# Rework of the main loop's cross-engine handshake, the split first load, and the move of denominator work to GpSimd and ScalarE

A Trainium2 kernel in Tile, reviewed for correctness before it was run.

## The reference

~~~python
import numpy as np
def setup_inputs():
    return {
        "x": np.random.randn(8192, 8192).astype(np.float32),
        "y": np.random.randn(8192, 8192).astype(np.float32),
    }
def reference(x: np.ndarray, y: np.ndarray) -> np.ndarray:
    x_norm = np.linalg.norm(x, axis=1, keepdims=True)
    y_norm = np.linalg.norm(y, axis=1, keepdims=True)
    return np.sum(x * y, axis=1) / (x_norm.squeeze() * y_norm.squeeze() + 1e-8)
import numpy as _np_drawn
_drawn = setup_inputs
def setup_inputs():
    _np_drawn.random.seed(166764961)
    return _drawn()
~~~

## The kernel before

This version passed the check below.

~~~python
from contextlib import ExitStack
import concourse.bass as bass
import concourse.tile as tile
from concourse import bass_utils, mybir
from concourse._compat import with_exitstack
FP32 = mybir.dt.float32
U8 = mybir.dt.uint8
ALU = mybir.AluOpType
ACTF = mybir.ActivationFunctionType
AX = mybir.AxisListType
EPS = 1e-8
XX, YY, XY = 0, 1, 2
def first_load_and_last_wait(nc):
    blocks = nc.m.functions[0].blocks
    body = next(b for b in blocks if any(i.opcode == "DMACopy" for i in b.instructions))
    load = next(i for i in body.instructions if i.opcode == "DMACopy")
    assert not load.sync_info.on_wait
    opening = blocks[0]
    head = list(opening.instructions)
    at = 1 + next(n for n, i in enumerate(head)
                  if i.opcode == "ISA" and i.engine == load.engine)
    body.instructions = [i for i in body.instructions if i.name != load.name]
    opening.instructions = head[:at] + [load] + head[at:]
    closing = blocks[-1]
    for b in blocks:
        waits = [i for i in b.instructions
                 if i.sync_info and any(
                     "stored" in (w.ant_name or "") for w in i.sync_info.on_wait)]
        if waits:
            b.instructions = [i for i in b.instructions if i.name not in {w.name for w in waits}]
            closing.instructions = waits + list(closing.instructions)
class Queue:
    def __init__(self, engine, sem):
        self.engine, self.sem, self.count, self.seen = engine, sem, 0, {}
    def wait(self, *marks):
        need = {}
        for sem, n in marks:
            if self.seen.get(id(sem), 0) < n:
                need[id(sem)] = (sem, max(n, need.get(id(sem), (sem, 0))[1]))
        for key, (sem, n) in need.items():
            self.engine.wait_ge(sem, n)
            self.seen[key] = n
    def done(self, ins):
        ins.then_inc(self.sem, 1)
        self.count += 1
        return self.sem, self.count
@with_exitstack
def kernel_body(
    ctx: ExitStack,
    tc: tile.TileContext,
    x: bass.AP,
    y: bass.AP,
    out: bass.AP,
):
    nc = tc.nc
    nc.at_finalize(first_load_and_last_wait)
    P = nc.NUM_PARTITIONS
    n_rows, K = x.shape
    nt = n_rows // P
    NB, SLOTS = 4, 3
    G = (nt - NB) // 2
    R = G // SLOTS
    SIDE, BANK, VJUNK = 4096, 512, 3072
    CUT = 2 * K - SIDE
    xg = x[0:G * 2 * P, :].rearrange("(r a p j) k -> r a p (j k)", a=SLOTS, p=P, j=2)
    yg = y[0:G * 2 * P, :].rearrange("(r a p j) k -> r a p (j k)", a=SLOTS, p=P, j=2)
    xv = x.rearrange("(t p) k -> t p k", p=P)
    yv = y.rearrange("(t p) k -> t p k", p=P)
    PIECES = [
        [("x", 8192, "A"), ("y", 8192, "A")],
        [("x", 8192, "A"), ("y", 8192, "A")],
        [("x", 8192, "A"), ("y", 4736, "A"), ("y", 3456, "A")],
        [("x", 3968, "A"), ("y", 3200, "A"), ("x", 2176, "A"), ("y", 640, "V"),
         ("y", 1024, "A"), ("y", 1280, "A"), ("x", 896, "A"), ("y", 896, "A"),
         ("x", 768, "A"), ("y", 384, "A"), ("y", 384, "A"), ("x", 384, "V"),
         ("y", 384, "A")],
    ]
    sb = ctx.enter_context(tc.tile_pool(name="sb", bufs=1))
    ps = ctx.enter_context(tc.tile_pool(name="ps", bufs=1, space=bass.MemoryType.PSUM))
    slots = [sb.tile([P, 2 * K], FP32, name=f"slot{s}") for s in range(SLOTS)]
    side = ps.tile([P, SIDE], FP32, name="side")
    junk = sb.tile([P, K], U8, name="junk")
    vjunk = sb.tile([P, VJUNK], U8, name="vjunk")
    gsum = sb.tile([P, 3, R, 2 * SLOTS], FP32, name="gsum")
    gnorm = sb.tile([P, 2, 2 * G], FP32, name="gnorm")
    gden = sb.tile([P, 2 * G], FP32, name="gden")
    part = sb.tile([P, 1], FP32, name="part")
    bsum = sb.tile([P, 3, NB], FP32, name="bsum")
    bnorm = sb.tile([P, 2, NB], FP32, name="bnorm")
    bden = sb.tile([P, NB], FP32, name="bden")
    base = sb.tile([P, 3], FP32, name="base")
    fin = sb.tile([P, 1], FP32, name="fin")
    ident = sb.tile([P, P], FP32, name="ident")
    dummy = sb.tile([P, 1], FP32, name="dummy")
    orow = sb.tile([G, P, 2], FP32, name="orow")
    dots = sb.tile([NB, P], FP32, name="dots")
    orl = sb.tile([NB, P], FP32, name="orl")
    def sem(name):
        return tc.alloc_semaphore(name)
    landed = [sem(f"landed{s}") for s in range(SLOTS)]
    for_act, for_dve = sem("for_act"), sem("for_dve")
    squared, x_squared, y_squared, partial, used = (
        sem(n) for n in ("squared", "x_squared", "y_squared", "partial", "used"))
    act, dve, pe, pool = (
        Queue(e, sem(n)) for e, n in (
            (nc.scalar, "act"), (nc.vector, "dve"), (nc.tensor, "pe"), (nc.gpsimd, "pool")))
    sp = Queue(nc.sync, None)
    def take(engine, s, n=1):
        engine.wait_ge(s, n).then_inc(s, -n)
    def square(src, acc, into=junk):
        return nc.scalar.activation(out=into, in_=src, func=ACTF.Square, accum_out=acc)
    def dot(a, b, acc, into, init=0.0):
        return nc.vector.tensor_tensor_reduce(
            out=into, in0=a, in1=b, scale=1.0, scalar=init, op0=ALU.mult, op1=ALU.add,
            accum_out=acc)
    def load(src, m):
        return nc.sync.dma_start(out=slots[m % SLOTS], in_=src).then_inc(landed[m % SLOTS], 16)
    again = [*landed, for_act, for_dve, squared, x_squared, y_squared, partial]
    class Piece:
        def __init__(self, b, n):
            self.which, self.w, self.engine = PIECES[b][n]
            before = [q for q in PIECES[b][:n] if q[0] == self.which]
            self.i, a = len(before), sum(q[1] for q in before)
            half = slots[b % SLOTS]
            xs, ys = half[:, a:a + self.w], half[:, K + a:K + a + self.w]
            self.x, self.src = xs, xs if self.which == "x" else ys
            self.dram = (xv if self.which == "x" else yv)[nt - NB + b, :, a:a + self.w]
            self.mark = (again.pop() if again and b == NB - 1 else sem(f"piece{b}_{n}"), 16)
    pieces = [[Piece(b, n) for n in range(len(PIECES[b]))] for b in range(NB)]
    with tc.tile_critical():
        load(xg[0, 0], 0)
        load(yg[0, 0], 1)
        load(xg[0, 1], 2)
        with nc.sync.Fori(0, R - 1) as r:
            for m in range(SLOTS, 3 * SLOTS):
                g, src = m // 2, (yg if m % 2 else xg)
                take(nc.sync, used)
                load(src[r + g // SLOTS, g % SLOTS], m)
        for m in range(2 * G - 3, 2 * G):
            sp.wait((used, m - 2 * G + SLOTS + 1))
            g, src = m // 2, (yg if m % 2 else xg)
            load(src[g // SLOTS, g % SLOTS], m)
        with nc.tensor.Fori(0, R):
            for m in range(2 * SLOTS):
                take(nc.tensor, landed[m % SLOTS], 16)
                nc.tensor.sem_inc(for_act, 1)
                nc.tensor.sem_inc(for_dve, 1)
        nc.scalar.memzero(dummy).then_inc(squared, 1)
        take(nc.scalar, squared)
        nc.scalar.sqrt(out=dummy, in_=dummy).then_inc(squared, 1)
        take(nc.scalar, squared)
        with nc.scalar.Fori(0, R) as r:
            for m in range(2 * SLOTS):
                s, q, c = slots[m % SLOTS], (YY if m % 2 else XX), m // 2 * 2
                take(nc.scalar, for_act)
                for j in range(2):
                    square(s[:, j * K:(j + 1) * K], gsum[:, q, r, c + j:c + j + 1]).then_inc(
                        squared, 1)
                    take(nc.scalar, squared)
                nc.scalar.sem_inc(y_squared if m % 2 else x_squared, 1)
        with nc.vector.Fori(0, R) as r:
            for a in range(SLOTS):
                xt, yt, c = slots[2 * a % SLOTS], slots[(2 * a + 1) % SLOTS], 2 * a
                take(nc.vector, for_dve)
                nc.vector.tensor_copy(out=side, in_=xt[:, CUT:])
                take(nc.vector, for_dve)
                take(nc.vector, x_squared)
                dot(xt[:, K:CUT], yt[:, K:CUT], part, xt[:, K:CUT]).then_inc(partial, 1)
                dot(xt[:, 0:K], yt[:, 0:K], gsum[:, XY, r, c:c + 1], xt[:, 0:K]).then_inc(
                    used, 1)
                take(nc.vector, partial)
                dot(side, yt[:, CUT:], gsum[:, XY, r, c + 1:c + 2], side, part).then_inc(
                    partial, 1)
                take(nc.vector, partial)
                take(nc.vector, y_squared)
                nc.vector.sem_inc(used, 1)
        pool.done(nc.gpsimd.memset(ident, 0.0))
        pool.wait((pool.sem, 1))
        identity = pool.done(nc.gpsimd.affine_select(
            out=ident, in_=ident, compare_op=ALU.not_equal, fill=1.0, base=0,
            pattern=[[-1, P]], channel_multiplier=1))
        class Ring:
            def __init__(self, tile_, queue):
                self.tile, self.queue, self.at, self.live = tile_, queue, 0, []
            def room(self, w):
                if self.at + w > self.tile.shape[-1]:
                    self.at = 0
                a, self.at = self.at, self.at + w
                old = [k for k in self.live if k[0] < a + w and k[1] > a]
                self.live = [k for k in self.live if k not in old] + [(a, a + w, None)]
                self.queue.wait(*[k[2] for k in old])
                return self.tile[:, a:a + w]
            def done(self, ins):
                a, b, _ = self.live.pop()
                mark = self.queue.done(ins)
                self.live.append((a, b, mark))
                return mark
        manys = {}
        for b in range(NB):
            ny = sum(1 for q in pieces[b] if q.which == "y")
            if ny > 1:
                m = max(len(pieces[b]) - ny, ny - 1 if b == NB - 1 else ny)
                parts = sb.tile([P, 3, m], FP32, name=f"parts{b}")
                manys[b] = parts, pool.done(nc.gpsimd.memset(parts, 0.0))
        ring = {"A": Ring(junk, act), "V": Ring(vjunk, dve)}
        def reciprocal(norm, den, squared, dotted):
            dve.wait(squared, dotted)
            m = dve.done(nc.vector.tensor_mul(out=den, in0=norm[:, 0], in1=norm[:, 1]))
            dve.wait(m)
            m = dve.done(nc.vector.tensor_scalar_add(out=den, in0=den, scalar1=EPS))
            dve.wait(m)
            return dve.done(nc.vector.reciprocal(out=den, in_=den))
        def flat(t):
            return t.rearrange("p q r c -> p q (r c)")
        def take_slot(b):
            if b < SLOTS:
                sp.wait((used, SLOTS + 1 + b))
            else:
                sp.wait(*freed[b - SLOTS])
        freed = {}
        stores = []
        last = NB - 1
        for b in range(NB):
            parts, m_zero = bsum[:, :, b:b + 1], None
            if b in manys:
                parts, m_zero = manys[b]
            take_slot(b)
            for p in pieces[b]:
                nc.sync.dma_start(out=p.src, in_=p.dram).then_inc(p.mark[0], 16)
            marks = []
            xmarks = []
            for n, p in enumerate(pieces[b]):
                chained = b == last and n == len(pieces[b]) - 1
                if not chained:
                    acc = parts[:, XX if p.which == "x" else YY, p.i:p.i + 1]
                    xy, init = parts[:, XY, p.i:p.i + 1], 0.0
                else:
                    dve.wait(*marks)
                    m_base = dve.done(nc.vector.tensor_reduce(
                        out=base, in_=parts, axis=AX.X, op=ALU.add))
                    acc, xy, init = fin, bsum[:, XY, b:b + 1], base[:, XY:XY + 1]
                zero = [m_zero] if m_zero else []
                if p.engine == "A":
                    act.wait(p.mark, *zero)
                    mk = ring["A"].done(square(p.src, acc, ring["A"].room(p.w)))
                else:
                    dve.wait(p.mark, *zero)
                    mk = ring["V"].done(dot(p.src, p.src, acc, ring["V"].room(p.w)))
                marks.append(mk)
                if p.which == "x":
                    xmarks.append((p.mark, mk))
                else:
                    over = p.w > VJUNK
                    dve.wait(p.mark, *zero, *[q[0] for q in xmarks],
                             *([q[1] for q in xmarks] if over else []),
                             *([m_base] if chained else []))
                    if over:
                        mk_dot = dve.done(dot(p.x, p.src, xy, p.x, init))
                    else:
                        mk_dot = ring["V"].done(
                            dot(p.x, p.src, xy, ring["V"].room(p.w), init))
                    marks.append(mk_dot)
                if chained:
                    m_fin, m_dot = mk, marks[-1]
                if b == last and n == 4:
                    act.wait(m_sum)
                    m_norm = act.done(nc.scalar.activation(
                        out=bnorm[:, :, 0:last], in_=bsum[:, 0:2, 0:last], func=ACTF.Sqrt))
                    m_den = reciprocal(bnorm[:, :, 0:last], bden[:, 0:last], m_norm, m_sum)
            if b in manys and b != last:
                dve.wait(*marks)
                m_sum = dve.done(nc.vector.tensor_reduce(
                    out=bsum[:, :, b:b + 1], in_=parts, axis=AX.X, op=ALU.add))
            freed[b] = marks
            if b == 0:
                act.wait(*[k for k in marks if k[0] is act.sem])
                m_norm = act.done(nc.scalar.activation(
                    out=gnorm, in_=flat(gsum)[:, 0:2], func=ACTF.Sqrt))
                m_g = reciprocal(gnorm, gden, m_norm, marks[-1])
                dve.wait(m_g)
                m_g = dve.done(nc.vector.tensor_mul(
                    out=gden, in0=flat(gsum)[:, XY], in1=gden))
                rows = []
                for j in range(2):
                    t = side[0:G, j * BANK:j * BANK + P]
                    pe.wait(identity, m_g)
                    mk = pe.done(nc.tensor.transpose(
                        out=t, in_=gden[:, j:2 * G:2], identity=ident))
                    dve.wait(mk)
                    rows.append(dve.done(nc.vector.tensor_copy(out=orow[:, :, j], in_=t)))
                stored = (sem("stored_groups"), 16)
            if b == 2:
                act.wait(*rows)
                nc.scalar.dma_start(
                    out=out[0:G * 2 * P].rearrange("(g q) -> g q", q=2 * P),
                    in_=orow.rearrange("g p j -> g (p j)")).then_inc(stored[0], 16)
        psl = [side[0:NB, j * BANK:j * BANK + P] for j in range(2, 4)]
        act.wait(m_base)
        m_xn = act.done(nc.scalar.activation(
            out=bnorm[:, 0, last:], in_=base[:, XX:XX + 1], func=ACTF.Sqrt))
        act.wait(m_fin)
        m_yn = act.done(nc.scalar.activation(
            out=bnorm[:, 1, last:], in_=fin, func=ACTF.Sqrt, bias=base[:, YY:YY + 1]))
        pe.wait(identity, m_dot)
        m_xy = pe.done(nc.tensor.transpose(out=psl[0], in_=bsum[:, XY, :], identity=ident))
        act.wait(m_xy)
        m_dots = act.done(nc.scalar.copy(out=dots, in_=psl[0]))
        dve.wait(m_xn, m_yn)
        mk = dve.done(nc.vector.tensor_scalar(
            out=bden[:, last:], in0=bnorm[:, 1, last:], scalar1=bnorm[:, 0, last:],
            scalar2=EPS, op0=ALU.mult, op1=ALU.add))
        dve.wait(mk)
        mk = dve.done(nc.vector.reciprocal(out=bden[:, last:], in_=bden[:, last:]))
        pe.wait(m_den, mk)
        mk = pe.done(nc.tensor.transpose(out=psl[1], in_=bden, identity=ident))
        dve.wait(mk, m_dots)
        mk = dve.done(nc.vector.tensor_mul(out=orl, in0=psl[1], in1=dots))
        sp.wait(mk)
        stored_last = (sem("stored_last"), 16)
        nc.sync.dma_start(
            out=out.rearrange("(t p) -> t p", p=P)[nt - NB:, :], in_=orl).then_inc(
                stored_last[0], 16)
        sp.wait(stored, stored_last)
_INS = ['x', 'y']
_OUTS = [((8192,), 'float32')]
def kernel(**inputs):
    import numpy as _np
    import concourse.bacc as _bacc
    import concourse.tile as _tile
    from concourse import mybir as _mybir
    from concourse.bass_utils import run_bass_kernel_spmd as _run
    nc = _bacc.Bacc("TRN2", target_bir_lowering=False, num_devices=1)
    arrays, args = {}, []
    for name in _INS:
        a = _np.ascontiguousarray(inputs[name])
        if a.dtype.kind in "iu":
            a = a.astype(_np.int64)
        arrays[f"in_{name}_dram"] = a
        args.append(nc.dram_tensor(f"in_{name}_dram", a.shape, _mybir.dt.from_np(a.dtype), kind="ExternalInput").ap())
    for i, (shape, dtype) in enumerate(_OUTS):
        dt = _mybir.dt.from_np(_np.dtype(dtype))
        args.append(nc.dram_tensor(f"out_{i}_dram", shape, dt, kind="ExternalOutput").ap())
    with _tile.TileContext(nc) as tc:
        kernel_body(tc, *args)
    r = _run(nc, [arrays], core_ids=[0])
    got = tuple(r.results[0][f"out_{i}_dram"] for i in range(len(_OUTS)))
    return got[0]
~~~

## The change

The change shortens the start-up and removes stalls from the vector stream. The first x load is split into a 16-partition head and the rest, and both DMAs are hoisted into the opening block. In the main loop TensorE collects `x_squared`, `dotted` and `y_squared` and releases the y slot, so VectorE issues its three dots without stopping, and the middle partial sum goes to its own `gpart` column. The denominators of the groups and of tiles 0 to 2 and the final group product move to GpSimd and the groups' transposed rows are evacuated by ScalarE, leaving VectorE only the reciprocals there.

~~~diff
--- before.py
+++ after.py
@@ -12,16 +12,16 @@
 XX, YY, XY = 0, 1, 2
 def first_load_and_last_wait(nc):
     blocks = nc.m.functions[0].blocks
     body = next(b for b in blocks if any(i.opcode == "DMACopy" for i in b.instructions))
-    load = next(i for i in body.instructions if i.opcode == "DMACopy")
-    assert not load.sync_info.on_wait
+    loads = [i for i in body.instructions if i.opcode == "DMACopy"][:2]
+    assert not any(i.sync_info.on_wait for i in loads)
     opening = blocks[0]
     head = list(opening.instructions)
     at = 1 + next(n for n, i in enumerate(head)
-                  if i.opcode == "ISA" and i.engine == load.engine)
-    body.instructions = [i for i in body.instructions if i.name != load.name]
-    opening.instructions = head[:at] + [load] + head[at:]
+                  if i.opcode == "ISA" and i.engine == loads[0].engine)
+    body.instructions = [i for i in body.instructions if i.name not in {k.name for k in loads}]
+    opening.instructions = head[:at] + loads + head[at:]
     closing = blocks[-1]
     for b in blocks:
         waits = [i for i in b.instructions
                  if i.sync_info and any(
@@ -61,8 +61,9 @@
     G = (nt - NB) // 2
     R = G // SLOTS
     SIDE, BANK, VJUNK = 4096, 512, 3072
     CUT = 2 * K - SIDE
+    HEAD = 16
     xg = x[0:G * 2 * P, :].rearrange("(r a p j) k -> r a p (j k)", a=SLOTS, p=P, j=2)
     yg = y[0:G * 2 * P, :].rearrange("(r a p j) k -> r a p (j k)", a=SLOTS, p=P, j=2)
     xv = x.rearrange("(t p) k -> t p k", p=P)
     yv = y.rearrange("(t p) k -> t p k", p=P)
@@ -83,9 +84,9 @@
     vjunk = sb.tile([P, VJUNK], U8, name="vjunk")
     gsum = sb.tile([P, 3, R, 2 * SLOTS], FP32, name="gsum")
     gnorm = sb.tile([P, 2, 2 * G], FP32, name="gnorm")
     gden = sb.tile([P, 2 * G], FP32, name="gden")
-    part = sb.tile([P, 1], FP32, name="part")
+    gpart = sb.tile([P, R, SLOTS], FP32, name="gpart")
     bsum = sb.tile([P, 3, NB], FP32, name="bsum")
     bnorm = sb.tile([P, 2, NB], FP32, name="bnorm")
     bden = sb.tile([P, NB], FP32, name="bden")
     base = sb.tile([P, 3], FP32, name="base")
@@ -96,12 +97,13 @@
     dots = sb.tile([NB, P], FP32, name="dots")
     orl = sb.tile([NB, P], FP32, name="orl")
     def sem(name):
         return tc.alloc_semaphore(name)
+    first = sem("first")
     landed = [sem(f"landed{s}") for s in range(SLOTS)]
     for_act, for_dve = sem("for_act"), sem("for_dve")
-    squared, x_squared, y_squared, partial, used = (
-        sem(n) for n in ("squared", "x_squared", "y_squared", "partial", "used"))
+    squared, x_squared, y_squared, dotted, used = (
+        sem(n) for n in ("squared", "x_squared", "y_squared", "dotted", "used"))
     act, dve, pe, pool = (
         Queue(e, sem(n)) for e, n in (
             (nc.scalar, "act"), (nc.vector, "dve"), (nc.tensor, "pe"), (nc.gpsimd, "pool")))
     sp = Queue(nc.sync, None)
@@ -114,9 +116,9 @@
             out=into, in0=a, in1=b, scale=1.0, scalar=init, op0=ALU.mult, op1=ALU.add,
             accum_out=acc)
     def load(src, m):
         return nc.sync.dma_start(out=slots[m % SLOTS], in_=src).then_inc(landed[m % SLOTS], 16)
-    again = [*landed, for_act, for_dve, squared, x_squared, y_squared, partial]
+    again = [*landed, for_act, for_dve, squared, x_squared, y_squared, dotted]
     class Piece:
         def __init__(self, b, n):
             self.which, self.w, self.engine = PIECES[b][n]
             before = [q for q in PIECES[b][:n] if q[0] == self.which]
@@ -127,9 +129,10 @@
             self.dram = (xv if self.which == "x" else yv)[nt - NB + b, :, a:a + self.w]
             self.mark = (again.pop() if again and b == NB - 1 else sem(f"piece{b}_{n}"), 16)
     pieces = [[Piece(b, n) for n in range(len(PIECES[b]))] for b in range(NB)]
     with tc.tile_critical():
-        load(xg[0, 0], 0)
+        nc.sync.dma_start(out=slots[0][0:HEAD], in_=xg[0, 0, 0:HEAD]).then_inc(first, 16)
+        nc.sync.dma_start(out=slots[0][HEAD:], in_=xg[0, 0, HEAD:]).then_inc(landed[0], 16)
         load(yg[0, 0], 1)
         load(xg[0, 1], 2)
         with nc.sync.Fori(0, R - 1) as r:
             for m in range(SLOTS, 3 * SLOTS):
@@ -139,42 +142,42 @@
         for m in range(2 * G - 3, 2 * G):
             sp.wait((used, m - 2 * G + SLOTS + 1))
             g, src = m // 2, (yg if m % 2 else xg)
             load(src[g // SLOTS, g % SLOTS], m)
+        nc.tensor.wait_ge(first, 16)
         with nc.tensor.Fori(0, R):
             for m in range(2 * SLOTS):
                 take(nc.tensor, landed[m % SLOTS], 16)
+                if m % 2:
+                    take(nc.tensor, x_squared)
                 nc.tensor.sem_inc(for_act, 1)
                 nc.tensor.sem_inc(for_dve, 1)
+                if m % 2:
+                    take(nc.tensor, dotted)
+                    take(nc.tensor, y_squared)
+                    nc.tensor.sem_inc(used, 1)
         nc.scalar.memzero(dummy).then_inc(squared, 1)
         take(nc.scalar, squared)
         nc.scalar.sqrt(out=dummy, in_=dummy).then_inc(squared, 1)
         take(nc.scalar, squared)
         with nc.scalar.Fori(0, R) as r:
             for m in range(2 * SLOTS):
                 s, q, c = slots[m % SLOTS], (YY if m % 2 else XX), m // 2 * 2
                 take(nc.scalar, for_act)
-                for j in range(2):
-                    square(s[:, j * K:(j + 1) * K], gsum[:, q, r, c + j:c + j + 1]).then_inc(
-                        squared, 1)
-                    take(nc.scalar, squared)
-                nc.scalar.sem_inc(y_squared if m % 2 else x_squared, 1)
+                square(s[:, 0:K], gsum[:, q, r, c:c + 1]).then_inc(squared, 1)
+                take(nc.scalar, squared)
+                square(s[:, K:], gsum[:, q, r, c + 1:c + 2]).then_inc(
+                    y_squared if m % 2 else x_squared, 1)
         with nc.vector.Fori(0, R) as r:
             for a in range(SLOTS):
                 xt, yt, c = slots[2 * a % SLOTS], slots[(2 * a + 1) % SLOTS], 2 * a
                 take(nc.vector, for_dve)
                 nc.vector.tensor_copy(out=side, in_=xt[:, CUT:])
                 take(nc.vector, for_dve)
-                take(nc.vector, x_squared)
-                dot(xt[:, K:CUT], yt[:, K:CUT], part, xt[:, K:CUT]).then_inc(partial, 1)
+                dot(xt[:, K:CUT], yt[:, K:CUT], gpart[:, r, a:a + 1], xt[:, K:CUT])
                 dot(xt[:, 0:K], yt[:, 0:K], gsum[:, XY, r, c:c + 1], xt[:, 0:K]).then_inc(
                     used, 1)
-                take(nc.vector, partial)
-                dot(side, yt[:, CUT:], gsum[:, XY, r, c + 1:c + 2], side, part).then_inc(
-                    partial, 1)
-                take(nc.vector, partial)
-                take(nc.vector, y_squared)
-                nc.vector.sem_inc(used, 1)
+                dot(side, yt[:, CUT:], gsum[:, XY, r, c + 1:c + 2], side).then_inc(dotted, 1)
         pool.done(nc.gpsimd.memset(ident, 0.0))
         pool.wait((pool.sem, 1))
         identity = pool.done(nc.gpsimd.affine_select(
             out=ident, in_=ident, compare_op=ALU.not_equal, fill=1.0, base=0,
@@ -202,14 +205,15 @@
                 m = max(len(pieces[b]) - ny, ny - 1 if b == NB - 1 else ny)
                 parts = sb.tile([P, 3, m], FP32, name=f"parts{b}")
                 manys[b] = parts, pool.done(nc.gpsimd.memset(parts, 0.0))
         ring = {"A": Ring(junk, act), "V": Ring(vjunk, dve)}
-        def reciprocal(norm, den, squared, dotted):
-            dve.wait(squared, dotted)
-            m = dve.done(nc.vector.tensor_mul(out=den, in0=norm[:, 0], in1=norm[:, 1]))
-            dve.wait(m)
-            m = dve.done(nc.vector.tensor_scalar_add(out=den, in0=den, scalar1=EPS))
-            dve.wait(m)
+        def denominator(norm, den, *marks):
+            pool.wait(*marks)
+            m = pool.done(nc.gpsimd.tensor_mul(out=den, in0=norm[:, 0], in1=norm[:, 1]))
+            pool.wait(m)
+            return pool.done(nc.gpsimd.tensor_scalar_add(out=den, in0=den, scalar1=EPS))
+        def reciprocal(den, mark):
+            dve.wait(mark)
             return dve.done(nc.vector.reciprocal(out=den, in_=den))
         def flat(t):
             return t.rearrange("p q r c -> p q (r c)")
         def take_slot(b):
@@ -217,8 +221,9 @@
                 sp.wait((used, SLOTS + 1 + b))
             else:
                 sp.wait(*freed[b - SLOTS])
         freed = {}
+        act_late = []
         stores = []
         last = NB - 1
         for b in range(NB):
             parts, m_zero = bsum[:, :, b:b + 1], None
@@ -265,9 +270,11 @@
                 if b == last and n == 4:
                     act.wait(m_sum)
                     m_norm = act.done(nc.scalar.activation(
                         out=bnorm[:, :, 0:last], in_=bsum[:, 0:2, 0:last], func=ACTF.Sqrt))
-                    m_den = reciprocal(bnorm[:, :, 0:last], bden[:, 0:last], m_norm, m_sum)
+                    m_den = denominator(bnorm[:, :, 0:last], bden[:, 0:last], m_norm)
+                if b == last and n == 6:
+                    m_den = reciprocal(bden[:, 0:last], m_den)
             if b in manys and b != last:
                 dve.wait(*marks)
                 m_sum = dve.done(nc.vector.tensor_reduce(
                     out=bsum[:, :, b:b + 1], in_=parts, axis=AX.X, op=ALU.add))
@@ -275,22 +282,29 @@
             if b == 0:
                 act.wait(*[k for k in marks if k[0] is act.sem])
                 m_norm = act.done(nc.scalar.activation(
                     out=gnorm, in_=flat(gsum)[:, 0:2], func=ACTF.Sqrt))
-                m_g = reciprocal(gnorm, gden, m_norm, marks[-1])
-                dve.wait(m_g)
-                m_g = dve.done(nc.vector.tensor_mul(
+                m_g = denominator(gnorm, gden, m_norm)
+                odd = gsum[:, XY].rearrange("p r (a j) -> p r a j", j=2)[:, :, :, 1]
+                pool.wait(marks[-1])
+                m_odd = pool.done(nc.gpsimd.tensor_add(out=odd, in0=odd, in1=gpart))
+            if b == 1:
+                m_g = reciprocal(gden, m_g)
+                pool.wait(m_g, m_odd)
+                m_g = pool.done(nc.gpsimd.tensor_mul(
                     out=gden, in0=flat(gsum)[:, XY], in1=gden))
                 rows = []
                 for j in range(2):
                     t = side[0:G, j * BANK:j * BANK + P]
                     pe.wait(identity, m_g)
                     mk = pe.done(nc.tensor.transpose(
                         out=t, in_=gden[:, j:2 * G:2], identity=ident))
-                    dve.wait(mk)
-                    rows.append(dve.done(nc.vector.tensor_copy(out=orow[:, :, j], in_=t)))
+                    act_late.append((t, mk, orow[:, :, j]))
                 stored = (sem("stored_groups"), 16)
             if b == 2:
+                for t, mk, into in act_late:
+                    act.wait(mk)
+                    rows.append(act.done(nc.scalar.copy(out=into, in_=t)))
                 act.wait(*rows)
                 nc.scalar.dma_start(
                     out=out[0:G * 2 * P].rearrange("(g q) -> g q", q=2 * P),
                     in_=orow.rearrange("g p j -> g (p j)")).then_inc(stored[0], 16)
~~~

## The check

The check is the build for the chip, then a run in the instruction-level simulator with its race detector on. The run must end, and the outputs must be finite and agree with the reference within bounds. The ways it can end:

A. it passes
B. a data race: two accesses to the same memory (SBUF, PSUM or DRAM) that nothing orders, a PSUM bank conflict among them
C. a semaphore race: a wait that different increments can meet, or an increment or clear that is not ordered with a wait and can change what the wait sees
D. deadlock or hang: instructions wait on each other for ever, whether the build finds the cycle, the simulator stops, or the run times out
E. NaN or inf turns up in an output or on the way
F. wrong values: finite, but they differ from the reference by more than the check allows
G. a read of memory that was never written or still holds another tile's data, or an access out of bounds
H. the build refuses the kernel: no space, an operand or instruction that the hardware rules do not allow, or a check of the builder such as low-precision accumulation
I. the chip stops the program with an error

## The review, before the run

**Semaphore counts, main loop (R = 10 trips, 6 loads each).**
- `for_act` and `for_dve` get 6 increments and 6 takes per trip.
- `squared` gets 6 and 6. `x_squared`, `y_squared` and `dotted` get 3 and 3, all taken on TensorE.
- `used` gets 3 increments from VectorE (second dot) and 3 from TensorE. Over the loop that is 60, of which SP takes 54, leaving 6 for the waits at 1 to 6.
- The two writers of `used` strictly alternate. VectorE's increment precedes `dotted`, which TensorE takes before its own. VectorE's next comes after a later `for_dve`.
- The semaphores recycled through `again` are all zero before tile 3's DMAs, because SP has waited for `used` ≥ 6.

No cycle of waits appears.

**Slots.** The x slot is written in place by the dots. TensorE takes `x_squared` before the second `for_dve`, so the squares have finished. The y slot is released after `dotted` and `y_squared`. Both are safe. `first` is awaited once on TensorE before its loop, so the 16 head partitions are covered.

**`side`, on VectorE.** This is the doubtful place. `nc.vector.tensor_copy(out=side, in_=xt[:, CUT:])` writes it, and `dot(side, yt[:, CUT:], ..., side)` reads and rewrites it.
- The old code had `take(nc.vector, partial)` just before that dot. It waited for the first dot, which completes after the copy, so it also ordered the copy with the read.
- The new code removes that take, because `gpart` removes the dependence on `part`. The dependence on `side` remains.
- The only wait left between copy and dot is the second `take(nc.vector, for_dve)`. TensorE raises it after `landed` and `x_squared`, and neither depends on the copy.
- Two dots stand between them, but no semaphore. The Trainium skill's "VectorE: DVE Perf Modes" says the pipeline drain does not make a same-engine read after write safe. It also reports that one intervening op hid the effect on silicon, so values may be right while the order is missing.
- The code elsewhere waits on its own engine for such pairs, for example `pool.wait(m)` between multiply and add, and `act.wait(m_fin)`.

The reverse edge, dot to the next trip's copy, is covered through `dotted`, TensorE and `for_dve`.

**`junk`, on ScalarE.** Inside the loop each write is ordered: `squared` between halves, then `x_squared` or `y_squared` through TensorE to `for_act`.
- At the exit, the last square (m = 59, second half) raises only `y_squared`, which ScalarE does not wait on before tile 0.
- Tile 0's first square writes the same `junk` after `act.wait(p.mark, ...)`. That DMA needs `used` ≥ 4, the 58th increment, which belongs to group 28. Group 29's last square is not implied.
- `Ring` starts with an empty `live` list, so it adds no wait. The old loop took `squared` after every square.

This is a second unordered pair, write after write.

**Tail.**
- `gpart` and odd `gsum` are read by GpSimd after `pool.wait(marks[-1])`, a VectorE mark later than the loop.
- `gden` passes GpSimd, VectorE, GpSimd, TensorE with a wait at each step.
- ScalarE's copies wait for the transposes. They read banks 0 and 1, while the later transposes use banks 2 and 3.
- `bden` passes GpSimd to VectorE by mark, then to TensorE through `m_den`.

**Space, shapes, numerics.** With 32-byte rounding, SBUF comes to about 212,384 bytes of about 212,800. `odd` is [P, 10, 3] with step 2 and matches `gpart`. GpSimd touches no PSUM. The sum split into `gpart` plus the odd column equals the old chained sum. No unwritten bytes are read.

**Hoisted loads.** Both are on SP, carry no waits and write disjoint partitions.

Least trusted: the copy into `side` followed by the third dot, where a needed wait went away with `partial`. The `junk` handover at loop exit is next.

Chances: A 23%, B 66%, C 4%, D 2%, E 1%, F 1%, G 1%, H 2%, I 0%.

Forecast: B.

## The result

The version failed with a data race.

~~~text
RaceCondition: Single-core race (core 0)
READ(side_64) without proper synchronization with prior op WRITE(side_64) which is DVE instruction #1, but this READ is only synchronized with DVE instructions through #0.
Prior Instruction I-191 : DVE TensorCopy out=[dt.float32@side_64_set:[[4096, 128], [1, 4096]]] in=[dt.float32@slot0_61_set+12288:[[16384, 128], [1, 4096]]] 
Current Instruction I-195 : DVE TENSOR_TENSOR_REDUCE out=[dt.float32@side_64_set:[[4096, 128], [1, 4096]], dt.float32@gsum_67_set:R[DVE_tmp_548][[180, 128], [1, 1]]] in=[dt.float32@side_64_set:[[4096, 128], [1, 4096]], dt.float32@slot1_62_set+12288:[[16384, 128], [1, 4096]], 0, 1] isa_opcode=174 verify=True op_name=TENSOR_TENSOR_REDUCE rd1_en=True subdim=0 shape=CustomDveShape.TTSS imm2=0.0 row=1 perf_max=0 stateful=False 
~~~

## The repair

A later version passed the same check. Against the failing version:

~~~diff
--- before.py
+++ after.py
@@ -101,8 +101,8 @@
     first = sem("first")
     landed = [sem(f"landed{s}") for s in range(SLOTS)]
     for_act, for_dve = sem("for_act"), sem("for_dve")
-    squared, x_squared, y_squared, dotted, used = (
-        sem(n) for n in ("squared", "x_squared", "y_squared", "dotted", "used"))
+    squared, x_done, y_done, used = (
+        sem(n) for n in ("squared", "x_done", "y_done", "used"))
     act, dve, pe, pool = (
         Queue(e, sem(n)) for e, n in (
             (nc.scalar, "act"), (nc.vector, "dve"), (nc.tensor, "pe"), (nc.gpsimd, "pool")))
@@ -117,7 +117,7 @@
             accum_out=acc)
     def load(src, m):
         return nc.sync.dma_start(out=slots[m % SLOTS], in_=src).then_inc(landed[m % SLOTS], 16)
-    again = [*landed, for_act, for_dve, squared, x_squared, y_squared, dotted]
+    again = [*landed, for_act, for_dve, squared, x_done, y_done]
     class Piece:
         def __init__(self, b, n):
             self.which, self.w, self.engine = PIECES[b][n]
@@ -148,12 +148,11 @@
             for m in range(2 * SLOTS):
                 take(nc.tensor, landed[m % SLOTS], 16)
                 if m % 2:
-                    take(nc.tensor, x_squared)
+                    take(nc.tensor, x_done, 2)
                 nc.tensor.sem_inc(for_act, 1)
                 nc.tensor.sem_inc(for_dve, 1)
                 if m % 2:
-                    take(nc.tensor, dotted)
-                    take(nc.tensor, y_squared)
+                    take(nc.tensor, y_done, 2)
                     nc.tensor.sem_inc(used, 1)
         nc.scalar.memzero(dummy).then_inc(squared, 1)
         take(nc.scalar, squared)
@@ -166,17 +165,18 @@
                 square(s[:, 0:K], gsum[:, q, r, c:c + 1]).then_inc(squared, 1)
                 take(nc.scalar, squared)
                 square(s[:, K:], gsum[:, q, r, c + 1:c + 2]).then_inc(
-                    y_squared if m % 2 else x_squared, 1)
+                    y_done if m % 2 else x_done, 1)
         with nc.vector.Fori(0, R) as r:
             for a in range(SLOTS):
                 xt, yt, c = slots[2 * a % SLOTS], slots[(2 * a + 1) % SLOTS], 2 * a
                 take(nc.vector, for_dve)
-                nc.vector.tensor_copy(out=side, in_=xt[:, CUT:])
+                nc.vector.tensor_copy(out=side, in_=xt[:, CUT:]).then_inc(x_done, 1)
                 take(nc.vector, for_dve)
                 dot(xt[:, K:CUT], yt[:, K:CUT], gpart[:, r, a:a + 1], xt[:, K:CUT])
                 dot(xt[:, 0:K], yt[:, 0:K], gsum[:, XY, r, c:c + 1], xt[:, 0:K]).then_inc(
                     used, 1)
-                dot(side, yt[:, CUT:], gsum[:, XY, r, c + 1:c + 2], side).then_inc(dotted, 1)
+                dot(side, yt[:, CUT:], gsum[:, XY, r, c + 1:c + 2], side).then_inc(y_done, 1)
+        act.wait((used, 2 * SLOTS))
         pool.done(nc.gpsimd.memset(ident, 0.0))
         pool.wait((pool.sem, 1))
         identity = pool.done(nc.gpsimd.affine_select(
~~~

## Why

**The fault.** In the vector loop, this line writes `side` and raises no semaphore:

`nc.vector.tensor_copy(out=side, in_=xt[:, CUT:])`

Three instructions of work later, this line reads `side`:

`dot(side, yt[:, CUT:], gsum[:, XY, r, c + 1:c + 2], side).then_inc(dotted, 1)`

Both run on VectorE. The check does not accept program order on one engine as a guarantee that the copy's data has arrived. VectorE must wait on something that implies the copy has completed.

The old loop had such a wait. Its first dot ended in `.then_inc(partial, 1)`, and `take(nc.vector, partial)` stood directly before the third dot. That take was there for the chained sum in `part`. The first dot comes after the copy on the same engine, so the same take also covered the write of `side`.

The change gave the middle sum its own column in `gpart` and removed the take. The data dependence through `part` went away, but the one through `side` stayed.

One wait is left between copy and third dot, the second `take(nc.vector, for_dve)`. TensorE raises that increment after `take(nc.tensor, landed[m % SLOTS], 16)` and `take(nc.tensor, x_squared)`. The first follows a DMA and the second follows ScalarE's square, so neither follows the copy.

**The message.** It names the copy as the prior write, "DVE instruction #1", and says the read is "only synchronized with DVE instructions through #0". So nothing VectorE had waited on covers the copy.

The operands are `slot0_61_set+12288` and `slot1_62_set+12288`. The offset is `CUT` = 16384 − 4096. Slots 0 and 1 as x and y occur only for `a` = 0, since `a` = 1 uses slots 2 and 0, and `a` = 2 uses slots 1 and 2. The same pair of lines is unordered for every `a`.

**What the repair does.** Two lines remove this race:
- The copy gains `.then_inc(x_done, 1)`.
- TensorE now does `take(nc.tensor, x_done, 2)` before it raises the second `for_dve`.

One of the two counts comes from the copy and one from ScalarE's second-half x square. VectorE's second take of `for_dve` therefore follows the copy's completion. The counts of two groups cannot mix. ScalarE's next x square and VectorE's next copy need increments that TensorE raises only after this take.

This is a cure, because a real wait now depends on the copy.

**Other lines of the repair.**
- `y_done`, taken by 2, merges `dotted` and `y_squared` into one count. The order it gives is the same as before.
- The `again` list is one entry shorter because `dotted` and `y_squared` became one semaphore.
- `act.wait((used, 2 * SLOTS))` is unrelated to `side`. It holds ScalarE until the 60th `used` increment, which TensorE raises after the last y square. That orders the loop's last write of `junk` before tile 0's first write of it.

**Not settled.** The message names one race, so nothing shows whether the check would also have refused the `junk` pair. The repair with `x_done` but without the `act.wait` line was not run. Nor does any run show whether the failing version's output values were right.

## On a chip

The Trainium skill's "VectorE: DVE Perf Modes" measured stale same-engine reads on trn2 between consecutive VectorE ops with no semaphore, and found that one intervening VectorE op removes the effect. Here two dots stand between the write and the read, so wrong values look unlikely, but that rests on an observation on other instructions and not on a guarantee. No chip run of this kernel is shown.

## The review in hindsight

The forecast was right, and it named the pair that the tool reported. The deciding step was to ask what else the removed `take(nc.vector, partial)` had been doing. The review saw that "`gpart` removes the dependence on `part`. The dependence on `side` remains."

It then closed the alternative by listing the one wait left, the second `for_dve`, and tracing its sources back to `landed` and `x_squared`. It also kept apart the order that the check wants and the values a chip would probably give, which fits the 1% it gave F.

Its second suspicion, `junk` at loop exit, matches the repair's `act.wait((used, 2 * SLOTS))`. No run shows whether that pair alone would have failed.

## What to carry to other kernels

When a semaphore wait is removed because its data dependence is gone, list every earlier instruction, on that engine or another, whose completion the wait also implied, and find a new wait for each one still needed. Two instructions on the same VectorE queue that write and then read one buffer need a wait that follows the writer's completion or an explicit drain between them, even with other work between them. Trace each wait left between the write and the read back to its increments, and check that at least one of those waits cannot be met before the write has completed.
